# A change to a kernel

A Trainium2 kernel in raw Bass. Each change is traced through the code before it is run; then its result is given, and at the end why.

## The inputs

From the reference program:

~~~python
D_MODEL = 1024
BATCH = 1
SEQ = 256
DEPTH = 2
GLA_HEADS = 4
GLA_DK = 64
GLA_DV = 128
GLA_RANK = 16
GLA_TAU = 16.0
GLA_CHUNK = 64
DIFF_HEADS = 4
DIFF_DH = 64
DIFF_DV = 2 * DIFF_DH
Q_BLOCK = 128
A_QK = GLA_HEADS * GLA_DK
A_V = GLA_HEADS * GLA_DV
B_QK = DIFF_HEADS * 2 * DIFF_DH
B_V = DIFF_HEADS * DIFF_DV
EVEN_IN = 2 * A_QK + 2 * A_V + GLA_RANK + 2 * B_QK + B_V
EVEN_MIX = A_V + B_V
DIL_PATTERNS = ((128, 1), (512, 4), (2048, 16))
DIL_GROUPS = 3
DIL_HEADS = 4
DIL_DH = 128
ODD_IN = DIL_GROUPS * 3 * DIL_HEADS * DIL_DH
ODD_MIX = DIL_HEADS * DIL_DH
D_FF = 2816
CONV_W = 3
EPS = 1e-6
N_EVEN = (DEPTH + 1) // 2
N_ODD = DEPTH // 2
HEAD_DIM = 64
D_MIX = D_MODEL
DN_HEADS = 6
DN_WIDTH = DN_HEADS * HEAD_DIM
FX_HEADS = 6
FX_WIDTH = FX_HEADS * HEAD_DIM
POOL_GROUPS = 4
POOL_WIDTH = D_MIX - DN_WIDTH - FX_WIDTH
POOL_GROUP_DIM = POOL_WIDTH // POOL_GROUPS
POOL_WINDOWS = (2, 4, 8, 16)
CONV_WIDTH = 4
DN_CHUNK = 64
FX_BLOCK = 128
N_EXPERTS = 8
TOP_K = 2
def setup_inputs(seed=0):
    out = dict(first_inputs(seed))
    for name, value in second_inputs(seed + 1).items():
        if name != "x":
            out[name + "_2"] = value
    return out
def setup_inputs(seed=0):
    import zlib
    import numpy as np
    out = dict(_drawn_inputs(seed))
    spreads = {}
    factors = {'ev_gla_gain': 4.326,
     'ev_dq_gain': 3.449,
     'ev_dk_gain': 3.798,
     'ev_lq1': 3.946,
     'ev_lk1': 8.0,
     'ev_diff_gain': 3.469,
     'od_q_gain': 8.0,
     'od_k_gain': 8.0,
     'ffn_conv_b': 4.644,
     'dn_onorm_2': 4.983,
     'fx_qnorm_2': 7.998,
     'fx_knorm_2': 8.0,
     'ev_lk2': 3.254,
     'pool_scale_2': 4.501,
     'norm2_2': 3.708}
    for name, (base, spread) in spreads.items():
        noise = np.random.default_rng([zlib.crc32(name.encode()), seed]).standard_normal(out[name].shape)
        drawn = base * np.exp(spread * noise) if base else spread * noise
        out[name] = __import__('jax').numpy.asarray(drawn.astype(out[name].dtype))
    for name, factor in factors.items():
        out[name] = (out[name] * factor).astype(out[name].dtype)
    return out
~~~

## The kernel

This version passes the check below. Parts that the changes do not touch are left out, as marked.

~~~python
import numpy as np
P = 128
S = 256
NT = S // P
D = 1024
KC = D // P
TW = 256
RING = 6
RAW = 3
SPLIT = 3
HALF = 1024
EPS = 1e-6
NEG = -1e30
D_FF, D_FFE, N_EXP = 2816, 1536, 8
G_FFN = D_FF // TW
G_EXP = D_FFE // TW
PASSES = 2
CH = 64
# ... lines 19 to 25 stand in the diff
M2_SUM_HALVES = {7: (0,), 0: (0, 1), 1: (0, 1), 2: (0, 1), 4: (1,), 5: (0, 1), 6: (0, 1)}
M2_UNITS = (3, 4, 5, 0, 1, 2, 6, 7, 8, 9, 10, 11, 12, 13, 14)
EV_IN, EV_OUT = 13, 4
EV_SEQ = ("ar", "aq", "ak", "ag0", "ag1", "bqk0", "bqk1", "av0", "av1", "bqk2", "bqk3", "bv0", "bv1")
# ... lines 30 to 107 left out
def build(nc, w_dram, x_dram, prm_dram, cst_dram, out_dram, stop=None):
# ... lines 109 to 118 left out
    HTB = nc.alloc_sbuf_tensor("HTB", [P, 2, KC, S], F32R)
    ht_at = nc.sbuf_base - 4 * 2 * KC * S
    htl_at = nc.sbuf_base - 4 * KC * S
    HTH, HTL = HTB[:, 0], HTB[:, 1]
# ... lines 123 to 196 left out
    def sem(name):
        if name not in sems:
            sems[name] = nc.alloc_semaphore(name)
        return sems[name]
# ... lines 201 to 209 left out
    def plan(key, bank, tile=None):
        if tile is None:
            n_full[bank] += 1
            uses[key] = (bank, n_use[bank], full[bank], n_full[bank])
        else:
            uses[key] = (bank, n_use[bank], w_used, tile + 1)
        n_use[bank] += 1
    class Rot:
        def __init__(self, banks):
            self.banks, self.k = banks, 0
        def __call__(self, key, tile=None):
            plan(key, self.banks[self.k % len(self.banks)], tile)
            self.k += 1
    def bank(key):
        return PS[uses[key][0]]
    def await_full(eng, key):
        eng.wait_ge(uses[key][2], uses[key][3])
    def release(ins, key):
        ins.then_inc(free[uses[key][0]], 1)
    def await_free_of(eng, key):
        eng.wait_ge(free[uses[key][0]], uses[key][1] + 1)
    def claim(pe, key):
        b, k = uses[key][:2]
        if k:
            pe.wait_ge(free[b], k)
# ... lines 235 to 237 left out
    def plan_norm(n):
        for b in range(4):
            plan(("norm", n, b), b if n in (1, 3, 5) else 4 + b)
    def plan_y(n, tile):
        for b in range(4):
            plan(("y", n, b), b, tile if b == 3 else None)
    def plan_attn_step(i, name, heads, groups, combine, rot, parts="st"):
# ... lines 245 to 254 left out
    def plan_out_t(name, chunks, rot):
        for j in range((chunks + 1) // 2):
            rot((name, "oT", j))
    def plan_even():
        tiles, rot = Rot([0, 1, 2, 3]), Rot([4, 5, 6, 7])
        for J, name in enumerate(EV_SEQ):
            tiles(("ev", name), BASE["ev_in"] + J)
        scores = lambda h: [("evd", "s", 2 * h, 0), ("evd", "s", 2 * h + 1, 0)]
        for key in [("ev", "la"), ("ev", "kwT"), ("ev", "att", 0), ("ev", "att", 1), ("ev", "ss", 0), ("ev", "ss", 1), *scores(0), *scores(1),
                    ("ev", "kv", 0), ("ev", "kv", 1), ("ev", "kv", 2), ("evd", "t", 0, 0), ("ev", "ss", 2), ("ev", "o", 0),
                    ("evd", "t", 1, 0), ("ev", "o", 1), ("ev", "ss", 3), *scores(2), *scores(3), ("ev", "oT", 0), ("ev", "oT", 1),
                    ("evd", "o", 0), ("evd", "o", 1), ("evd", "t", 2, 0), ("evd", "t", 3, 0)]:
            rot(key)
        plan(("ev", "oT", 2), 7)
        plan(("ev", "oT", 3), 4)
        plan_y("ev", BASE["ev_out"] + EV_OUT - 1)
    def plan_odd():
        t0 = BASE["od_in"]
        rot = Rot([0, 1, 2, 3, 4, 5, 6, 7])
# ... lines 274 to 279 left out
        def plan_heads(what, h, banks):
            for g in range(3):
                plan(("od", what, h, g), banks[g])
# ... lines 283 to 286 left out
        plan(("od", "o", 0), 2)
        plan_heads("t", 1, (6, 0, 1))
        plan_heads("s", 3, (4, 5, 7))
        plan(("od", "o", 1), 6)
        plan_heads("t", 2, (4, 5, 7))
        plan_heads("t", 3, (4, 5, 7))
        plan(("od", "o", 2), 6)
# ... lines 294 to 300 stand in the diff
        for J, jj in enumerate(M2_SEQ):
            tiles((m, "in", jj), t0 + J)
        def pair(what, *s):
# ... lines 304 to 333 left out
        rot((m, "ss", 6))
        step_yx(5)
        pair("qk")
# ... lines 337 to 344 stand in the diff
        rot((m, "kv", 0))
        rot((m, "py"))
        pair_f("t", 0)
# ... lines 348 to 351 left out
        pair_f("t", 1)
        pair_f("s", 2)
        rot((m, "vp", 2))
# ... lines 355 to 362 stand in the diff
    def plan_ffn(n, groups):
        ffn_k0[n] = list(n_use)
        for b in range(4, 8):
# ... lines 366 to 371 left out
    def plan_moe(p):
        if p:
            for b in range(4):
                plan(("y", moe_name[p], b), b)
        rot = Rot([4, 5, 6, 7])
# ... lines 377 to 393 left out
    for st in order:
# ... lines 395 to 402 left out
        elif st[0] == "router":
            plan(("router", "logits"), 4)
            for b in range(4):
                plan(("y", moe_name[0], b), b)
            plan(("router", "place"), 7)
# ... lines 408 to 427 left out
    ev = NS()
    a = Carve()
    ev.arT = a(256)
    ev.T1, ev.MN, ev.B, ev.EB, ev.ENB, ev.EW, ev.QD, ev.KD, ev.KW = [a(512) for _ in range(9)]
    ev.KWT = v3(a(512), 2)
    ev.V = v3(a(1024), 2)
    ev.GG = v3(a(1024), 2)
    ev.ATT = v3(a(1024), 8)
    ev.ST = a(3 * 512).rearrange("p (n c r v) -> p n c r v", n=3, c=2, r=2)
    ev.SQ = v3(a(1024), 2)
    ev.RS = v3(a(1024), 2)
    ev.QK = a(2048).rearrange("p (j c t) -> p j c t", j=4, c=2)
    ev.BV = v3(a(1024), 2)
    ev.SM = a(2 * 384).rearrange("p (u g k) -> p u g k", u=2, g=1)
    ev.EX = a(4 * 384).rearrange("p (u g k) -> p u g k", u=4, g=1)
    ev.OSQ = v3(a(1024), 2)
    ev.WC = a(2 * 384).rearrange("p (u g k) -> p u g k", u=2, g=1)
    ev.PT = a(2 * 384).rearrange("p (u g k) -> p u g k", u=2, g=1)
# ... lines 446 to 453 left out
    od.EX = a(2 * 1152).rearrange("p (u g k) -> p u g k", u=2, g=3)
    a(WL1_AT - a.at)
    od.PT = a(2 * 1152).rearrange("p (u g k) -> p u g k", u=2, g=3)
    od.V += [v3(a(1024), 2)]
    m2 = NS()
# ... lines 459 to 461 left out
    m2.Y = v3(Yf, 9)
    QKNf = a(6 * 256)
    m2.QKN = v3(QKNf, 6)
    m2.QD = v3(a(768), 3)
    KBf = a(768)
    m2.KB = v3(KBf, 3)
    m2.EGB = v3(a(768), 3)
    m2.KBG = v3(a(768), 2)
    m2.KDEC = v3(a(768), 2)
    m2.VB = v3(a(768), 2)
    m2.FQK = v3(a(1536), 6)
    m2.FV = v3(a(768), 2)
    m2.ZG = v3(a(768), 2)
    m2.DEC = quad(a(768))
    m2.ATQ = m2.DEC
    m2.AT = quad(a(768))
    m2.OF = quad(a(768))
    m2.M1 = quad(a(768))
    m2.UI, m2.DI = quad(MX[:, 0:768]), quad(MX[:, 768:1536])
    m2.MB = a(2304).rearrange("p (h k) -> p h k", h=6)
    m2.S = a(768).rearrange("p (b c v) -> p b c v", b=2, c=3)
    m2.SQ = v3(a(1024), 2)
    m2.RS = v3(a(1024), 2)
    m2.XP = v3(a(512), 2)
    m2.PX = v3(a(512), 2)
    m2.OSQ = v3(Yf[:, 1536:2304], 2)
    m2.ROW = HN[0:8, 0, :].rearrange("p (r t) -> p r t", t=256)
    m2.ROW2 = HN[0:8, 1, :].rearrange("p (r t) -> p r t", t=256)
    m2.WT = Yf[:, 0:768].rearrange("p (c t) -> p c t", c=3)
    m2.UU = Yf[:, 768:1536].rearrange("p (t n) -> p t n", t=2)
    m2.SM = QKNf[:, 0:768].rearrange("p (u k) -> p u k", u=2)
    m2.PT = QKNf[:, 768:1536].rearrange("p (u k) -> p u k", u=2)
    m2.EX = KBf.rearrange("p (u k) -> p u k", u=2)
# ... lines 495 to 509 left out
    mo.LG, mo.EX, mo.PB, mo.GATE, mo.POS = [a(16) for _ in range(5)]
# ... lines 511 to 520 left out
    st_mx, st_sum, st_ri = Stats.get(24), Stats.get(24), Stats.get(24)
# ... lines 522 to 537 left out
    def bank4(key, n=4):
# ... lines 539 to 551 left out
    prev_mixer = {"ffn0": "ev", "ffn1": "od", "ffn2": "m0"}
# ... lines 553 to 560 left out
        sl = raw_slot(t)
# ... lines 562 to 564 left out
    mixer_tiles = {"ev": EV_IN + EV_OUT, "od": OD_IN + OD_OUT, "m0": M2_IN + M2_OUT, "m1": M2_IN + M2_OUT}
# ... lines 566 to 701 left out
    def _(pe):
        mm = pe.matmul
        def products(out, wt_first, name, h, wc, act, ac, start, stop):
            for n, (wt, ht) in enumerate(((MWH, HTH), (MWH, HTL), (MWL, HTH)) if wt_first else ((MWH, HTH), (MWL, HTH), (MWH, HTL))):
                w, a = wt[:, h % SPLIT, wc], ht[:, act, ac]
                ins = mm(out, w if wt_first else a, a if wt_first else w, start=(start and n == 0), stop=(stop and n == 2),
                         skip_group_check=True)
# ... lines 709 to 756 left out
        def in_channel_half(name, j, key, hf, units=2):
# ... lines 758 to 796 left out
        def in_channel(name, j, key, units=2):
# ... lines 798 to 802 left out
        def done(ins, key):
            ins.then_inc(uses[key][2], 1)
        def sums(key, sq, sqname, n, mat, o=0, w=512):
# ... lines 806 to 842 left out
        def transposed(name, j, chunks):
            key = (name, "oT", j)
            claim(pe, key)
            for k, c in enumerate(chunks):
                for t in range(NT):
                    ins = pe.transpose(bank(key)[:, k * 256 + t * P:k * 256 + (t + 1) * P], HN[:, t, c * P:(c + 1) * P], ident)
            done(ins, key)
# ... lines 850 to 872 left out
        def even():
# ... lines 874 to 921 left out
            def gla_out(t):
# ... lines 923 to 929 left out
                for n in (2 * t, 2 * t + 1):
# ... lines 931 to 933 left out
                    for c in range(2):
                        ins = mm(bank(key)[half[n % 2], c * 256:(c + 1) * 256], ev.QD[:, c * 256 + n * CH:c * 256 + (n + 1) * CH],
                                 ev.ST[:, n - 1, c].rearrange("p r v -> p (r v)"), start=False, stop=(n == 2 * t + 1 and c == 1),
                                 skip_group_check=True)
# ... lines 938 to 959 left out
            def values(h):
                await_free_of(pe, ("evd", "t", h, 0))
                await_free_of(pe, ("ev", f"bv{h // 2}"))
                for n in range(NT):
# ... lines 964 to 966 left out
                    for kt in range(n + 1):
                        b = n + kt
                        ins = mm(bank(key)[:, h * P:(h + 1) * P], ev.PT[:, h % 2, 0, b * P:(b + 1) * P], ev.BV[:, kt, h * P:(h + 1) * P],
                                 start=(kt == 0), stop=(kt == n))
# ... lines 971 to 991 left out
            for j in range(2):
                await_free_of(pe, ("ev", "oT", j))
# ... lines 994 to 1004 left out
            for j in range(2, 4):
                await_free_of(pe, ("ev", "oT", j))
            for c in (4, 5):
                out_chunk("ev", c, c)
            out_last_tile("ev", EV_OUT, (6, 7))
        def odd():
# ... lines 1011 to 1031 left out
            def turned(h):
                pe.wait_ge(sem("od_w"), 2 * h + 2)
                for g in range(3):
                    key = ("od", "t", h, g)
                    claim(pe, key)
                    for b in range(3):
                        ins = pe.transpose(bank(key)[:, b * P:(b + 1) * P], od.EX[:, h % 2, g, b * P:(b + 1) * P], ident)
                    done(ins, key)
            def values(h):
                key = ("od", "o", h)
                claim(pe, key)
                for g in range(3):
# ... lines 1044 to 1046 left out
                    for kt in range(NT):
                        ins = mm(bank(key)[:, kt * P:256], od.V[g][:, kt, h * P:(h + 1) * P], od.PT[:, h % 2, g, kt * 256:256 + kt * P],
                                 start=(g == 0 and kt == 0), stop=(g == 2 and kt == NT - 1), skip_group_check=True)
# ... lines 1050 to 1093 left out
        def mixer2(m, l):
# ... lines 1095 to 1160 left out
                        key = (m + "f", "s", 2 * g + r)
                        ins = mm(bank(key)[:, o:o + w], m2.FQK[half[r], g, n * P:(n + 1) * P], m2.FQK[half[r], 3 + g, 0:w], start=True, stop=True)
                        if n:
                            done(ins, key)
# ... lines 1165 to 1188 stand in the diff
            def pooled():
                key = (m, "py")
                claim(pe, key)
# ... lines 1192 to 1254 left out
            def state_read(n):
# ... lines 1256 to 1259 left out
                for c in range(3):
                    mm(bank(key)[half[n % 2], c * P:(c + 1) * P], m2.QD[:, c, cols], m2.S[:, n % 2, c, :], start=(c == 0), stop=False,
                       skip_group_check=True)
            def chunk_read(t):
                key = (m, "o", t)
                for c in range(2):
                    for h in range(6):
                        ins = mm(bank(key)[half[c], h * 64:(h + 1) * 64], m2.ATQ[half[c], t, h, :], m2.UU[half[c], t, h * 64:(h + 1) * 64],
                                 start=(t == 0 and c == 0 and h == 0), stop=(h == 5), skip_group_check=True)
                done(ins, key)
            def m2_chunk(c, **flags):
                out_chunk(m, M2_OUT_CHUNKS.index(c), c, **flags)
# ... lines 1272 to 1319 left out
            fx_turn(2)
            state_out(3)
            state_read(3)
# ... lines 1323 to 1345 stand in the diff
        def residual_in(name, banks=range(4)):
            for b in banks:
                claim(pe, ("y", name, b))
                mm(PS[b][:, :], ident, X[:, b // 2, (b % 2) * 512:(b % 2 + 1) * 512], start=True, stop=False, skip_group_check=True)
# ... lines 1350 to 1359 left out
        def moe(p):
# ... lines 1361 to 1402 left out
            def up(gs, i):
# ... lines 1404 to 1407 left out
                for half in range(2):
# ... lines 1409 to 1411 left out
                    for k in range(KC // 2):
                        kk = half * (KC // 2) + k
                        cols = slice(k * 512, (k + 1) * 512)
                        for n, (x, w) in enumerate(((XH, EWH), (XL, EWH), (XH, EWL))):
                            ins = mm(PS[b][:, :], x[:, e % 2, kk, :], w[sl][:, cols], start=(kk == 0 and n == 0), stop=(kk == KC - 1 and n == 2),
                                     skip_group_check=True)
# ... lines 1418 to 1420 left out
            def down(gs, i):
# ... lines 1422 to 1428 left out
                for c in range(2):
                    for n, (gh, w) in enumerate(((GRH, EWH), (GRH, EWL), (GRL, EWH))):
                        for hf in range(2):
                            o = c * D + hf * 512
                            ins = mm(PS[4 + hf][:, :], gh[:, gs % 2, c * P:(c + 1) * P], w[sl][:, o:o + 512],
                                     start=(gs % G_EXP == 0 and c == 0 and n == 0), stop=(gs % G_EXP == G_EXP - 1 and c == 1 and n == 2),
                                     skip_group_check=True)
# ... lines 1436 to 1438 left out
            def last_down():
# ... lines 1440 to 1444 left out
                for hf in range(2):
                    for c in range(2):
                        for n, (gh, w) in enumerate(((GRH, EWH), (GRH, EWL), (GRL, EWH))):
# ... lines 1448 to 1450 left out
                            ins = mm(PS[4 + hf][:, :], gh[:, gs % 2, c * P:(c + 1) * P], w[sl][:, o:o + 512],
                                     start=False, stop=(c == 1 and n == 2), skip_group_check=True)
                    ins.then_inc(w_used if hf else sem("moe_half"), 1)
            def scatter(e, i):
                for b in (4, 5):
                    pe.wait_ge(free[b], k0[b] + e + 1 + 2 * i)
                for t in range(NT):
                    for hf in range(2):
                        for n, y in enumerate((YH[:, hf * 512:(hf + 1) * 512], YL[hf][:, :])):
                            ins = mm(PS[2 * t + hf][:, :], GS[:, t * P:(t + 1) * P], y, start=False, stop=False, skip_group_check=True)
                ins.then_inc(sem("moe_scattered"), 1)
            def last_scatter():
                for hf in range(2):
                    for n, y in enumerate((YH[:, hf * 512:(hf + 1) * 512], YL[hf][:, :])):
# ... lines 1465 to 1468 left out
                        for t in range(NT):
                            ins = mm(PS[2 * t + hf][:, :], GS[:, t * P:(t + 1) * P], y, start=False, stop=(n == 1), skip_group_check=True)
# ... lines 1471 to 1481 left out
        def ffn(name, groups, kind):
# ... lines 1483 to 1488 left out
            def up(gs, i, first=False):
                for half in range(2):
# ... lines 1491 to 1493 left out
                    for c in range(2):
                        b = 4 + 2 * half + c
                        pe.wait_ge(free[b], k0[b] + gs + body * i)
                        for kk in range(KC):
# ... lines 1498 to 1500 left out
                            if parted(gs, i):
                                mm(PS[b][:, 0:256], WH[:, sl, o:o + P], HTH[:, kk, :], start=(kk == 0), stop=False, skip_group_check=True)
                                mm(PS[b][:, 0:256], WH[:, sl, o:o + P], HTL[:, kk, :], start=False, stop=False, skip_group_check=True)
                            else:
                                mm(PS[b][:, :], WH[:, sl, o:o + P], HTB[:, :, kk, :], start=(kk == 0), stop=False, skip_group_check=True)
                            ins = mm(PS[b][:, 0:256], WL[:, sl, o:o + P], HTH[:, kk, :], start=False, stop=(kk == KC - 1),
                                     skip_group_check=True)
                    ins.then_inc(w_used, 1)
            def down(gs, i, j):
# ... lines 1510 to 1517 left out
                for tt in range(NT):
                    for hfs in halves:
                        for c in range(2):
                            for n, (gh, wt) in enumerate(((GHH, WH), (GHH, WL), (GHL, WH))):
                                for hf in hfs:
                                    o = c * D + hf * 512
                                    ins = mm(PS[2 * tt + hf][:, :], gh[:, gs % 2, c, tt * P:(tt + 1) * P], wt[:, sl, o:o + 512],
                                             start=(gs == 0 and c == 0 and n == 0), stop=(last and c == 1 and n == 2),
                                             skip_group_check=True)
# ... lines 1527 to 1562 left out
    def _(act):
        A = act.activation
# ... lines 1565 to 1575 left out
        def last_norm():
            def square(t, h):
                await_free_of(act, ("y", resid_of[7], 2 * t + h))
                cols, part = slice(h * 512, (h + 1) * 512), st_ss[:, 2 * t + h:2 * t + h + 1]
                return A(HN[:, t, cols], X[:, t, cols], ACT.Square, scale=D ** -0.5, accum_out=part)
            def root(t, ins):
# ... lines 1582 to 1584 left out
                ins = A(rs, rs, ACT.Exp, scale=-0.5)
# ... lines 1586 to 1590 left out
            def rows_turned(t):
                key = ("norm", 7, 2 * t)
                await_full(act, key)
                release(A(HT[:, 0:4, t * P:(t + 1) * P], bank4(key), ACT.Copy), key)
# ... lines 1595 to 1603 left out
            for h in range(2):
                cols = slice(h * 512, (h + 1) * 512)
                A(HN[:, 1, cols], X[:, 1, cols], ACT.Copy, scale=st_rs[:, 1:2]).then_inc(sem("hn"), 1)
            normed_hi(1)
        def first_norm():
            act.wait_ge(s_in[0], 16)
            for h in range(2):
                cols, part = slice(h * 512, (h + 1) * 512), st_ss[:, h:h + 1]
                ins = A(HN[:, 0, cols], X[:, 0, cols], ACT.Square, scale=D ** -0.5, accum_out=part)
# ... lines 1613 to 1618 left out
            A(st_rs[:, 0:1], st_rs[:, 0:1], ACT.Exp, scale=-0.5).then_inc(sem("rstd"), 1)
            act.wait_ge(sem("first_sum"), 1)
            link(A(st_rs[:, 1:2], st_ss[:, 2:3], ACT.Ln, scale=1.0 / D, bias=eps))
            A(st_rs[:, 1:2], st_rs[:, 1:2], ACT.Exp, scale=-0.5).then_inc(sem("rstd"), 1)
        def norm(n):
# ... lines 1624 to 1631 left out
            for t in range(NT if n else 0):
                for h in range(2):
                    await_free_of(act, ("y", resid_of[n], 2 * t + h))
                    cols, part = slice(h * 512, (h + 1) * 512), st_ss[:, 2 * t + h:2 * t + h + 1]
                    ins = A(HN[:, t, cols], X[:, t, cols], ACT.Square, scale=D ** -0.5, accum_out=part)
# ... lines 1637 to 1642 left out
                A(rs, rs, ACT.Exp, scale=-0.5).then_inc(sem("rstd"), 1)
# ... lines 1644 to 1646 left out
            if n < 7:
                for c in range(KC):
# ... lines 1649 to 1655 left out
                    A(HTH[:, c, :], bank(("norm", n, b))[:, k * 256:(k + 1) * 256], ACT.Copy,
                      scale=g[:, n * KC + c:n * KC + c + 1]).then_inc(sem("ht_hi"), 1)
# ... lines 1658 to 1664 left out
        def normed_hi(t):
            act.wait_ge(sem("hn"), 2 * (7 * NT + t) + 2)
            A(HNH[:, t, :], HN[:, t, :], ACT.Copy).then_inc(sem("hn_hi"), 1)
        def hi(name, j, i):
            t = BASE[name] + j
            await_raw(act, t, 2 * i)
            if j >= SPLIT:
# ... lines 1672 to 1678 stand in the diff
                    act.wait_ge(sem("od_e"), 4)
                else:
                    await_full(act, ("od", "o", 3))
            A(WH[:, j % SPLIT, :], tile_ap(t), ACT.Copy).then_inc(hi_done, 2)
# ... lines 1683 to 1686 left out
        def hi_half(name, h):
# ... lines 1688 to 1695 left out
            A(MWH[:, h % SPLIT, :], half_ap(name, h), ACT.Copy).then_inc(hi_done, 1)
# ... lines 1697 to 1700 left out
        def rsqrt(key, rs, name, scale, o=0, w=512):
            await_full(act, key)
            release(A(rs[:, o:o + w], bank(key)[:, o:o + w], ACT.Ln, scale=scale, bias=eps), key)
            await_free_of(act, key)
            A(rs[:, o:o + w], rs[:, o:o + w], ACT.Exp, scale=-0.5).then_inc(sem(name), 1)
        def attn_step(i, name, heads, groups, combine, SM, EX, PT, parts="et"):
            if i < heads and "e" in parts:
                for c in range(combine):
# ... lines 1709 to 1717 left out
                    for n, sl in enumerate((slice(0, P), slice(P, 384))):
                        j = 2 * u + n
                        ins = A(EX[:, b, :, sl], SM[:, u % 2, :, sl], ACT.Exp, bias=st_mx[:, j:j + 1],
                                accum_out=st_sum[:, j:j + 1])
                    ins.then_inc(sem(name + "_e"), 1)
            if i >= 1 and "t" in parts:
                for g in range(groups):
                    key = (name, "t", i - 1, g)
                    await_full(act, key)
                    release(A(PT[:, (i - 1) % 2, g, :], bank(key)[:, 0:384], ACT.Copy), key)
# ... lines 1728 to 1730 left out
        def out_norm(name, t, heads, width, sq, sname):
# ... lines 1732 to 1738 left out
            link(A(st_or[:, o], st_o[:, o], ACT.Ln, scale=1.0 / width, bias=eps))
            A(st_or[:, o], st_or[:, o], ACT.Exp, scale=-0.5).then_inc(sem(sname), 1)
        def out_hi(ins):
            ins.then_inc(sem("out_hi"), 1)
        def out_T(name, j):
            key = (name, "oT", j)
            await_full(act, key)
            out_hi(A(HTH[:, 2 * j:2 * j + 2, :].rearrange("p a b -> p (a b)"), bank(key)[:, :], ACT.Copy))
        def m2_out_T(m, j):
            key = (m, "oT", j)
            await_full(act, key)
            c, n = M2_OT[j][0], len(M2_OT[j])
            out_hi(A(HTH[:, c:c + n, :].rearrange("p a b -> p (a b)"), bank(key)[:, 0:256 * n], ACT.Copy))
        def copy_half(dst, key, j):
            await_full(act, key)
            release(A(dst[:, :, j * 256:(j + 1) * 256], v3(bank(key)[:, :], 2), ACT.Copy), key)
        def even():
# ... lines 1756 to 1770 left out
            def exps(h):
                for c in range(2):
# ... lines 1773 to 1776 left out
                    for n, sl in enumerate((slice(0, P), slice(P, 384))):
                        j = 2 * u + n
                        ins = A(ev.EX[:, u % 4, 0, sl], ev.SM[:, u % 2, 0, sl], ACT.Exp, bias=st_mx[:, j:j + 1], accum_out=st_sum[:, j:j + 1])
                    ins.then_inc(sem("evd_e"), 1)
            def turned(h):
                key = ("evd", "t", h, 0)
                await_full(act, key)
                release(A(ev.PT[:, h % 2, 0, :], bank(key)[:, 0:384], ACT.Copy), key)
# ... lines 1785 to 1787 left out
            release(A(ev.arT[0:16, :], bank(key)[0:16, 0:256], ACT.Copy), key)
# ... lines 1789 to 1805 left out
            link(A(ev.T1, ev.T1, ACT.Exp, scale=-1.0))
# ... lines 1807 to 1809 left out
            A(ev.EB, ev.B, ACT.Exp, scale=1.0 / 16)
            A(ev.ENB, ev.B, ACT.Exp, scale=-1.0 / 16).then_inc(sem("ev_a"), 1)
            act.wait_ge(sem("ev_b"), 2)
            A(ev.EW, ev.EW, ACT.Exp, scale=1.0 / 16).then_inc(sem("ev_a"), 1)
# ... lines 1814 to 1819 left out
            kt = ("ev", "kwT")
            await_full(act, kt)
            release(A(ev.KWT.rearrange("p a b -> p (a b)"), bank(kt)[:, :], ACT.Copy), kt)
# ... lines 1823 to 1871 left out
        def odd():
            fd = feed(2)
            def values(g):
                for t in range(NT):
                    key = ("od", "in", 3 * g + 2, t)
                    await_full(act, key)
                    release(A(od.V[g][:, t, :], bank(key)[:, :], ACT.Copy), key)
            def roots(n):
# ... lines 1880 to 1883 left out
                for t in range(NT):
                    o = slice(4 * t, 4 * t + 4)
                    act.wait_ge(sem("od_ss"), 2 * (n - n // 3) + t + 1)
                    link(A(st_or[:, o], st_o[:, o], ACT.Ln, scale=1.0 / 128, bias=eps))
                    A(st_or[:, o], st_or[:, o], ACT.Exp, scale=-0.5).then_inc(sem("od_rs"), 1)
            def gained(n):
                g, k = divmod(n, 3)
                gain = prm("odk") if k else st_gain[:, 1:2]
                for t in range(NT):
# ... lines 1893 to 1895 left out
                    release(A(dst, bank4(key), ACT.Copy, scale=gain), key)
            def exps(h):
                attn_step(h, "od", 4, 3, 1, od.SM, od.EX, od.PT, "e")
            def turned(h):
                attn_step(h + 1, "od", 4, 3, 1, od.SM, od.EX, od.PT, "t")
            def out_hi_of(h):
                await_full(act, ("od", "o", h))
                out_hi(A(HTH[:, h, :], bank(("od", "o", h))[:, 0:256], ACT.Copy))
# ... lines 1904 to 1933 left out
        def mixer2(m, l):
# ... lines 1935 to 1943 left out
            A(RX, abf[0:6, :], ACT.Copy)
            link(A(RA, abf[0:6, :], ACT.Abs, bias=prm(f"dtb{l}")[0:6, :]))
            link(A(RA, RA, ACT.Exp, scale=-1.0))
            A(RA, RA, ACT.Ln, bias=one[0:6, :]).then_inc(ra, 1)
            A(BT, abf[32:38, :], ACT.Copy).then_inc(ra, 1)
            link(A(RC, abf[64:70, :], ACT.Copy))
            link(A(RF, RC, ACT.Abs, bias=prm(f"fb{l}")[0:6, :]))
            link(A(RF, RF, ACT.Exp, scale=-1.0))
# ... lines 1952 to 1967 left out
            def beta():
                act.preload_act_table(ACT.Silu)
                act.wait_ge(ra, 3)
                link(A(BT, BT, ACT.Tanh, scale=0.5))
                A(BT, BT, ACT.Identity, scale=0.5, bias=half1[0:6, :]).then_inc(ra, 1)
            def taps_of(j):
                for u in [u for u in (2 * j, 2 * j + 1) if u < 9]:
                    ins = A(m2.Y[:, u, :], bank((m, "in", j))[:, (u % 2) * 256:(u % 2) * 256 + 256], ACT.Copy, scale=taps[:, u, 3:4])
# ... lines 1976 to 1985 left out
            def row_columns():
# ... lines 1987 to 1989 left out
                A(st_gc[:, :, 0, :], rows[:, :, 0, :], ACT.Copy).then_inc(sem(m + "_gc"), 1)
                A(st_gc[:, :, 1, :], rows[:, :, 3, :], ACT.Copy)
                A(st_tm[:, :, 2, :], rows[:, :, 2, :], ACT.Copy)
# ... lines 1993 to 1999 left out
            def fx_exp(g):
                for h in (2 * g, 2 * g + 1):
                    act.wait_ge(sem(m + "f_mx"), h + 1)
                    if h >= 2:
                        await_full(act, (m + "f", "t", h - 2))
                    for n, sl in enumerate((slice(0, P), slice(P, 384))):
# ... lines 2006 to 2011 stand in the diff
                    await_full(act, key)
                    release(A(m2.PT[:, h % 2, :], bank(key)[:, 0:384], ACT.Copy), key)
            def next_tile(J):
# ... lines 2015 to 2020 left out
            def out_root(t):
                act.wait_ge(sem(m + "_oss"), t + 1)
                o = slice(t * 8, t * 8 + 6)
                link(A(st_or[:, o], st_o[:, o], ACT.Ln, scale=1.0 / 64, bias=eps))
                A(st_or[:, o], st_or[:, o], ACT.Exp, scale=-0.5).then_inc(sem(m + "_ors"), 1)
# ... lines 2026 to 2057 left out
            release(A(m2.FV[:, :, 0:P], v3(bank(key)[:, :], 2)[:, :, P:256], ACT.Copy), key)
# ... lines 2059 to 2077 left out
            release(A(m2.FV[:, :, P:384], v3(bank(key)[:, :], 2), ACT.Copy), key)
            fd(25)
            for t in range(NT):
                key = (m, "u", t)
                await_full(act, key)
                release(A(m2.UU[:, t, :], bank(key)[:, 0:384], ACT.Copy), key)
            key = (m, "in", 11)
            await_full(act, key)
            release(A(m2.XP, v3(bank(key)[:, :], 2), ACT.Copy), key)
            fx_exp(0)
            fd(26)
# ... lines 2089 to 2094 stand in the diff
            ps = prm(f"pscale{l}")
            for c in range(2):
# ... lines 2097 to 2114 stand in the diff
            act.wait_ge(sem("r_mx"), 1)
            for t in range(NT):
                ins = A(mo.EX[:, t * 8:t * 8 + 8], mo.LG[:, t * 8:t * 8 + 8], ACT.Exp, bias=st_mx[:, t:t + 1],
                        accum_out=st_sum[:, t:t + 1])
            ins.then_inc(sem("r_e"), 1)
        def moe(p):
# ... lines 2121 to 2127 left out
            def hi(tile, i):
# ... lines 2129 to 2137 left out
                A(EWH[tile % SPLIT][:, :], tile_ap(w0 + tile), ACT.Copy).then_inc(sem("moe_hi"), 1)
            def stage(e, i):
                A(XH[:, e % 2, :, :], of_expert(mo.XG, e, i), ACT.Copy).then_inc(sem("moe_xh"), 1)
# ... lines 2141 to 2145 left out
            for hf in range(2):
                for c in range(KC):
                    key = ("moe", p, "gx", hf, c)
                    if c % 2 == 0:
                        await_full(act, key)
                        release(A(mo.XG[:, c, 4 * hf:4 * hf + 4, :].rearrange("p e s -> p (e s)"), bank(key)[:, :], ACT.Copy,
                                  scale=g[:, 7 * KC + c:7 * KC + c + 1]), key)
                    if hf and c in MOE_TURN_BEHIND:
# ... lines 2154 to 2156 left out
                        release(A(mo.SELT[:, 2 * j:2 * j + 2, :].rearrange("p e t -> p (e t)"), bank(key)[:, :], ACT.Copy), key)
# ... lines 2158 to 2163 left out
            def expert_out(e, i):
                act.wait_ge(w_used, w0 + moe_tile(G_EXP * e + G_EXP - 1, "down") + 1 + 3 * BODY * i)
                gate = mo.GSL[:, e:e + 1] if isinstance(i, int) else mo.GSL[:, bass.ds(2 * i + e, 1)]
                for hf in range(2):
                    ins = A(YH[:, hf * 512:(hf + 1) * 512], PS[4 + hf][:, :], ACT.Copy, scale=gate)
                ins.then_inc(sem("moe_yh"), 1)
            def group(gs, i):
# ... lines 2171 to 2186 left out
                A(GRH[:, hb, :], PS[b][:, 0:256], ACT.Copy).then_inc(sem("moe_gh"), 1)
# ... lines 2188 to 2191 left out
            for hf in range(2):
# ... lines 2193 to 2196 left out
                A(YH[:, hf * 512:(hf + 1) * 512], PS[4 + hf][:, :], ACT.Copy, scale=mo.GSL[:, N_EXP - 1:N_EXP]).then_inc(sem("moe_yh_last"), 1)
            key = ("y", name, 1)
            await_full(act, key)
            release(A(X[:, 0, 512:1024], PS[1][:, :], ACT.Copy), key)
        def ffn(name, groups, kind):
# ... lines 2202 to 2208 left out
            def low_halves(half, gs, i, first):
# ... lines 2210 to 2212 left out
                for c in range(2):
                    A(ff.U[:, gs % 2, half, c, :], PS[4 + 2 * half + c][:, 256:512], ACT.Copy).then_inc(sem(name + "_low"), 1)
# ... lines 2215 to 2218 left out
            def group(gs, i, first=False):
# ... lines 2220 to 2229 left out
                else:
                    off = PRM["conv0" if name == "ffn0" else "conv1"][0]
                    for half, dst in enumerate((ff.YG, ff.YV)):
# ... lines 2233 to 2239 left out
                        for c in range(2):
# ... lines 2241 to 2244 left out
                            ins = A(dst[:, hb, c, :], src, ACT.Identity, scale=col(2), bias=col(3))
# ... lines 2246 to 2252 left out
                A(GHH[:, hb].rearrange("p c t -> p (c t)"), f(ff.GH[:, hb]), ACT.Copy).then_inc(sem(name + "_gh"), 1)
# ... lines 2254 to 2282 left out
    def _(dve):
# ... lines 2284 to 2379 left out
        def await_out_hi():
            out_parts[0] += 1
            dve.wait_ge(sem("out_hi"), out_parts[0])
# ... lines 2383 to 2395 left out
        def attn_step(i, name, heads, groups, combine, SM, EX, WC, masks, row=None):
# ... lines 2397 to 2434 left out
        def attn_out(name, heads, width, col):
            dve.wait_ge(sem(name + "_e"), heads)
            link(dve.reciprocal(st_ri[:, 0:2 * heads], st_sum[:, 0:2 * heads]))
            for n in range(NT):
                key = (name, "o", n)
                await_full(dve, key)
                o = bank(key)[:, 0:heads * width].rearrange("p (h v) -> p h v", h=heads)
                ri = st_ri[:, 0:2 * heads].rearrange("p (h n) -> p h n", n=2)[:, :, n]
                dst = HN[:, n, col:col + heads * width].rearrange("p (h v) -> p h v", h=heads)
                release(TT(dst, o, bc(ri, 2, width), MUL), key)
        def out_lo(key, c, n):
            await_out_hi()
            flat = lambda x: x[:, c:c + n, :].rearrange("p a b -> p (a b)")
            release(TT(flat(HTL), bank(key)[:, 0:256 * n], flat(HTH).bitcast(F32), SUB), key)
# ... lines 2449 to 2457 left out
        def even():
# ... lines 2459 to 2491 left out
            def combined(h):
# ... lines 2493 to 2495 left out
                link(dve.reciprocal(st_ri[:, 4 * h:4 * h + 4], st_sum[:, 4 * h:4 * h + 4]))
                link(TS(st_rl, st_ri[:, 4 * h + 2:4 * h + 4], st_nlam, None, MUL))
                e = 2 * (h % 2)
                sls = (slice(0, P), slice(P, 384))
                for n, sl in enumerate(sls):
                    ins = TS(ev.EX[:, e + 1, 0, sl], ev.EX[:, e + 1, 0, sl], st_rl[:, n:n + 1], None, MUL)
                link(ins)
                for n, sl in enumerate(sls):
                    ins = STT(ev.WC[:, h % 2, 0, sl], ev.EX[:, e, 0, sl], st_ri[:, 4 * h + n:4 * h + n + 1], ev.EX[:, e + 1, 0, sl], MUL, ADD)
# ... lines 2505 to 2585 left out
        def odd():
# ... lines 2587 to 2589 left out
            def normed(n):
# ... lines 2591 to 2595 left out
                for t in range(NT):
# ... lines 2597 to 2603 left out
                    dve.sem_inc(sem("od_qn"), 1)
            def softmax(h):
                attn_step(h, "od", 4, 3, 1, od.SM, od.EX, None, lambda g: dm[:, g, :])
            def divided(h):
                dve.wait_ge(sem("od_e"), h + 1)
                link(dve.reciprocal(st_ri[:, 2 * h:2 * h + 2], st_sum[:, 2 * h:2 * h + 2]))
                for n, sl in enumerate((slice(0, P), slice(P, 384))):
                    ex = od.EX[:, h % 2, :, sl]
                    TS(ex, ex, st_ri[:, 2 * h + n:2 * h + n + 1], None, MUL).then_inc(sem("od_w"), 1)
            def out_lo_of(h):
                out_lo(("od", "o", h), h, 1)
# ... lines 2615 to 2639 left out
        def mixer2(m, l):
# ... lines 2641 to 2659 left out
            def normed(k):
# ... lines 2661 to 2673 left out
                dve.sem_inc(sem(m + "_nu"), 1)
                if j >= 3:
                    dve.sem_inc(free[uses[key][0]], 1)
            h3 = lambda ap: ap.rearrange("p (h v) -> p h v", h=6)
            offd, identc = v3(cst("offd"), 6), cst("identc")
            def decayed():
                dve.wait_ge(sem(m + "_dec"), 1)
                for r in range(2):
                    key = (m, "kk", r)
# ... lines 2683 to 2689 stand in the diff
                    dve.wait_ge(sem(m + "_of0"), r + 1)
                    TT(of_half(m2.UI, r), over_heads(identc, 3), of_half(m2.OF, r), SUB).then_inc(sem(m + "_ui"), 1)
            def first_inverse():
                for r in range(2):
# ... lines 2694 to 2721 left out
            def fx_softmax(h):
                key = (m + "f", "s", h)
                if h >= 2:
                    dve.wait_ge(sem(m + "f_e"), h - 1)
                await_full(dve, key)
                for n, sl in enumerate((slice(0, P), slice(P, 384))):
                    ins = STT(m2.SM[:, h % 2, sl], bank(key)[:, sl], st_gc[:, n, 1, h:h + 1], m2.MB[:, h, sl], ADD, ADD)
                release(ins, key)
                await_free_of(dve, key)
# ... lines 2731 to 2736 stand in the diff
                us = [u for u in (2 * j, 2 * j + 1) if u < 9]
                last = {}
                for s in (1, 2, 3):
# ... lines 2740 to 2747 left out
                if j < 4:
                    dve.wait_ge(sem(m + "_c1"), j + 1)
                    dve.sem_inc(free[uses[key][0]], 1)
# ... lines 2751 to 2783 left out
            def gated(t):
# ... lines 2785 to 2789 left out
                dve.sem_inc(free[uses[key][0]], 1)
# ... lines 2791 to 2839 left out
            fx_softmax(1)
            for c in range(2):
                key = (m, "w", c)
# ... lines 2843 to 2878 stand in the diff
            key = ("router", "logits")
            await_full(dve, key)
            LG, MASK = mo.LG, mo.MASK
# ... lines 2882 to 2907 left out
            dve.sem_inc(sem("more"), 1)
            select(1)
        def gates():
            t2 = lambda ap: ap.rearrange("p (t e) -> p t e", t=2)
            EX_, PB, MASK = mo.EX, mo.PB, mo.MASK
            dve.wait_ge(sem("r_e"), 1)
            link(dve.reciprocal(st_ri[:, 0:2], st_sum[:, 0:2]))
            link(TT(t2(PB), t2(EX_), bc(st_ri[:, 0:2], 2, 8), MUL))
            link(TT(PB, PB, MASK[:, 0:16], MUL))
            link(dve.tensor_reduce(st_sum[:, 2:4], t2(PB), AX.X, ADD))
            link(dve.reciprocal(st_ri[:, 2:4], st_sum[:, 2:4]))
            link(TT(t2(mo.GATE), t2(PB), bc(st_ri[:, 2:4], 2, 8), MUL))
# ... lines 2920 to 3184 left out
        for half in range(2):
# ... lines 3186 to 3205 left out
~~~

## The check

Each version is built for the chip and then run in the instruction-level simulator with its race detector on. The run must end, and the outputs must be finite and agree with the reference within bounds. A version can fail by a data race, a semaphore race, a deadlock, NaN or inf, wrong values, a read of memory that it has not written, or a refusal by the build. The simulator fills memory that was never written with NaN and refuses most reads of bytes that still belong to an earlier tile. The race detector takes semaphore waits and drains, with what follows from them, as order. Queue order serves between TensorE's matmuls and transposes, except in the row-tile case below; on another engine it does not order a compute instruction's write after an earlier compute instruction's read, whatever the distance. It also counts as data races, when nothing orders them, two engines on one PSUM bank and 32-partition quadrant, reads included; two matmuls from different row tiles of one tiling mode into one bank and quadrant; and two Pool instructions in which different Q7 cores both read or both write the same 16 partitions, the cores being counted from each operand's start partition. A wait on an engine's compute instruction covers its earlier compute instructions. Most reads of SBUF or PSUM bytes last written under another tensor's name are refused, padding included.

## Change 1, to the kernel above

~~~diff
--- before.py
+++ after.py
@@ -19,7 +19,7 @@
 NCH = S // CH
 DN_H, FX_H = 6, 6
 LAMBDA_INIT = 0.8 - 0.6
-M2_OUT_CHUNKS = (6, 7, 4, 5, 3, 2, 0, 1)
+M2_OUT_CHUNKS = (6, 7, 3, 4, 5, 2, 0, 1)
 POOL_WINDOWS = (2, 4, 8, 16)
 M2_SEQ = (7, 0, 1, 2, 3, 8, 9, 4, 5, 6, 10, 11)
 M2_SUM_ORDER = [7, 0, 1, 2, 4, 5, 6]
@@ -294,7 +294,7 @@
         plan(("od", "o", 3), 4)
         plan_y("od", BASE["od_out"] + OD_OUT - 1)
     GD_STEPS = 5
-    M2_OT = [(4, 5), (3,), (0, 1), (2,)]
+    M2_OT = [(0, 1), (2,)]
     def plan_m2(m):
         t0 = BASE[f"{m}_in"]
         tiles, rot = Rot([0, 1, 2, 3]), Rot([4, 5, 6, 7])
@@ -337,8 +337,8 @@
         pair("u")
         pair_f("s", 0)
         pair("w")
-        for n in range(NT):
-            plan((m + "f", "o", n), 2 + n)
+        for g in range(2):
+            plan((m + "f", "o", g), 2 + g)
         for t in range(NT):
             plan((m, "o", t), 4 + t)
         rot = Rot([0, 1, 6, 7])
@@ -355,8 +355,9 @@
         rot((m, "kv", 2))
         pair_f("t", 2)
         rot((m, "vp", 3))
-        rot = Rot([6, 7])
-        for j in range(4):
+        rot((m + "f", "o", 2))
+        rot = Rot([7, 6])
+        for j in range(len(M2_OT)):
             rot((m, "oT", j))
         plan_y(m, BASE[f"{m}_out"] + M2_OUT - 1)
     ffn_k0 = {}
@@ -1165,24 +1166,22 @@
             def fx_turn(g):
                 for h in (2 * g, 2 * g + 1):
                     key = (m + "f", "t", h)
-                    pe.wait_ge(sem(m + "f_e"), h + 1)
+                    pe.wait_ge(sem("fx_divided"), FX_H * l + h + 1)
                     claim(pe, key)
                     for b in range(3):
                         ins = pe.transpose(bank(key)[:, b * P:(b + 1) * P], m2.EX[:, h % 2, b * P:(b + 1) * P], ident)
                     done(ins, key)
             def fx_values(g):
+                key = (m + "f", "o", g)
+                claim(pe, key)
                 for h in (2 * g, 2 * g + 1):
                     await_free_of(pe, (m + "f", "t", h))
-                    for n in range(NT):
-                        key = (m + "f", "o", n)
-                        if h == 0:
-                            claim(pe, key)
-                        for kt in range(n + 1):
-                            b = n + kt
-                            ins = mm(bank(key)[:, h * 64:(h + 1) * 64], m2.PT[:, h % 2, b * P:(b + 1) * P], m2.FV[:, kt, h * 64:(h + 1) * 64],
-                                     start=(kt == 0), stop=(kt == n))
-                        if h == FX_H - 1:
-                            done(ins, key)
+                for kt in range(NT):
+                    for r in range(2):
+                        h = 2 * g + r
+                        ins = mm(bank(key)[half[r], kt * P:256], m2.FV[:, kt, h * 64:(h + 1) * 64], m2.PT[:, r, kt * 256:256 + kt * P],
+                                 start=(kt == 0), stop=(kt == NT - 1), skip_group_check=True)
+                done(ins, key)
             def sums_of(i):
                 k, hv = M2_SUM_ORDER.index(i), M2_SUM_HALVES[i]
                 sums((m, "ss", i), m2.SQ[:, k % 2, :], m + "_sq", k + 1, blk64, 256 * hv[0], 256 * len(hv))
@@ -1323,23 +1322,19 @@
             fx_values(2)
             await_free_of(pe, (m, "vp", 3))
             chunk_read(1)
-            for n in range(NT):
-                await_free_of(pe, (m + "f", "o", n))
-            for j in range(2):
-                transposed(m, j, M2_OT[j])
             await_free_of(pe, (m, "pz"))
             m2_chunk(6, first=True)
             m2_chunk(7)
+            for g in range(2):
+                await_free_of(pe, (m + "f", "o", g))
+                m2_chunk(3 + g)
             for t in range(NT):
                 await_free_of(pe, (m, "o", t))
-            for j in range(2, 4):
+            for j in range(len(M2_OT)):
                 transposed(m, j, M2_OT[j])
-            for j in range(2):
-                await_free_of(pe, (m, "oT", j))
-            m2_chunk(4)
+            await_free_of(pe, (m + "f", "o", 2))
             m2_chunk(5)
-            m2_chunk(3)
-            for j in range(2, 4):
+            for j in range(len(M2_OT)):
                 await_free_of(pe, (m, "oT", j))
             m2_chunk(2)
             out_last_tile(m, M2_OUT, M2_OUT_CHUNKS[-2:])
@@ -1672,7 +1667,7 @@
                 act.wait_ge(w_used, t - SPLIT + 1 + 2 * RAW * i)
             else:
                 if prev_mixer[name] != "od":
-                    await_full(act, (prev_mixer[name], "oT", 3))
+                    await_full(act, (prev_mixer[name], "oT", 3 if prev_mixer[name] == "ev" else len(M2_OT) - 1))
                 elif j == 0:
                     await_full(act, ("od", "tr", 7, 1))
                 elif j == 1:
@@ -2006,6 +2001,17 @@
                         j = 2 * h + n
                         ins = A(m2.EX[:, h % 2, sl], m2.SM[:, h % 2, sl], ACT.Exp, bias=st_mx[:, j:j + 1], accum_out=st_sum[:, j:j + 1])
                     ins.then_inc(sem(m + "f_e"), 1)
+            def fx_divided(g):
+                for h in (2 * g, 2 * g + 1):
+                    act.wait_ge(sem("fx_ri"), FX_H * l + h + 1)
+                    for n, sl in enumerate((slice(0, P), slice(P, 384))):
+                        j = 2 * h + n
+                        ins = A(m2.EX[:, h % 2, sl], m2.EX[:, h % 2, sl], ACT.Copy, scale=st_ri[:, j:j + 1])
+                    ins.then_inc(sem("fx_divided"), 1)
+            def fx_out_hi(g):
+                key = (m + "f", "o", g)
+                await_full(act, key)
+                out_hi(A(HTH[:, 3 + g, :], bank(key)[:, 0:256], ACT.Copy))
             def fx_turned(g):
                 for h in (2 * g, 2 * g + 1):
                     key = (m + "f", "t", h)
@@ -2089,6 +2095,7 @@
             key = (m, "py")
             await_full(act, key)
             release(A(m2.PX.rearrange("p a b -> p (a b)"), bank(key)[:, :], ACT.Copy), key)
+            fx_divided(0)
             fx_turned(0)
             key = (m, "pz")
             await_full(act, key)
@@ -2097,18 +2104,22 @@
                 ins = A(HTH[:, 6 + c, :], bank(key)[:, c * 256:(c + 1) * 256], ACT.Copy, scale=ps[:, c:c + 1])
             out_hi(ins)
             fx_exp(1)
+            fx_divided(1)
+            fx_out_hi(0)
             fx_turned(1)
             out_square(0)
             fx_exp(2)
+            fx_divided(2)
             out_root(0)
+            fx_out_hi(1)
             fx_turned(2)
             out_square(1)
             out_root(1)
-            for j in range(2):
-                m2_out_T(m, j)
+            fx_out_hi(2)
+            fd(27)
+            m2_out_T(m, 0)
             fd(28)
-            for j in range(2, 4):
-                m2_out_T(m, j)
+            m2_out_T(m, 1)
             fd(31)
             ffn_ahead(m)
         def router():
@@ -2683,7 +2694,6 @@
                     await_full(dve, key)
                     release(TT(of_half(m2.AT, r), bank_half(key), of_half(m2.DEC, r), MUL), key)
                     await_free_of(dve, key)
-                    dve.sem_inc(sem(m + "_at"), 1)
                 for r in range(2):
                     TT(of_half(m2.OF, r), of_half(m2.AT, r), over_heads(offd[:, 0, :], 3), MUL).then_inc(sem(m + "_of0"), 1)
                 for r in range(2):
@@ -2731,6 +2741,12 @@
                 for n, sl in enumerate((slice(0, P), slice(P, 384))):
                     ins = dve.tensor_reduce(st_mx[:, 2 * h + n:2 * h + n + 1], m2.SM[:, h % 2, sl], AX.X, MAX, negate=True)
                 ins.then_inc(sem(m + "f_mx"), 1)
+            def fx_shares(g):
+                for h in (2 * g, 2 * g + 1):
+                    dve.wait_ge(sem(m + "f_e"), h + 1)
+                    dve.reciprocal(st_ri[:, 2 * h:2 * h + 2], st_sum[:, 2 * h:2 * h + 2]).then_inc(sem("fx_ri"), 1)
+            def fx_out_lo(g):
+                out_lo((m + "f", "o", g), 3 + g, 1)
             def convolved(j):
                 key = (m, "in", j)
                 dve.wait_ge(sem(m + "_c0"), j + 1)
@@ -2843,36 +2859,41 @@
                 await_full(dve, key)
                 wt = m2.WT.rearrange("p g (t c i) -> p c t g i", t=2, c=2)[:, c]
                 release(dve.tensor_copy(wt, bank_half(key)), key)
+            fx_shares(0)
             state(0)
             fd(26)
             new_values(1)
             fx_softmax(2)
             fx_softmax(3)
             state(1)
+            fx_shares(1)
             key = (m, "pz")
             await_out_hi()
             ps = prm(f"pscale{l}")
             for c in range(2):
                 ins = STT(HTL[:, 6 + c, :], bank(key)[:, c * 256:(c + 1) * 256], ps[:, c:c + 1], HTH[:, 6 + c, :].bitcast(F32), MUL, SUB)
             release(ins, key)
+            fx_out_lo(0)
             fx_softmax(4)
             new_values(2)
             fx_softmax(5)
+            fx_shares(2)
             out_sums(0)
             state(2)
             dve.wait_ge(sem(m + "_z"), 1)
             zg = m2.ZG.rearrange("p t (h v) -> p (t h) v", v=64)
             link(TT(zg, zg, bc(prm(f"onorm{l}"), 1, 12), MUL))
             gated(0)
+            fx_out_lo(1)
             new_values(3)
-            attn_out(m + "f", 6, 64, 384)
             out_sums(1)
             gated(1)
-            for j in range(2):
+            fx_out_lo(2)
+            fd(27)
+            for j in range(len(M2_OT)):
                 out_lo((m, "oT", j), M2_OT[j][0], len(M2_OT[j]))
-            fd(28)
-            for j in range(2, 4):
-                out_lo((m, "oT", j), M2_OT[j][0], len(M2_OT[j]))
+                if j == 0:
+                    fd(28)
             fd(31)
             resid(m)
         def router():
~~~

### Trace

**Step 1. Inventory, in diff order.**
- `M2_OUT_CHUNKS` becomes (6,7,3,4,5,2,0,1).
- `M2_OT` shrinks to [(0,1),(2,)].
- `plan_m2`: keys `(m+"f","o",g)` on banks 2 and 3. `o,2` is appended to Rot([0,1,6,7]). The oT keys use banks 7 and 6.
- PE `fx_turn` waits `fx_divided`. `fx_values` writes a transposed result, one key per head pair.
- PE tail: chunks 6, 7, 3, 4, then two oT transposes, then 5, 2 and the last two.
- ACT `hi`: the oT index becomes `len(M2_OT) - 1` for m mixers.
- ACT: new `fx_divided`, `fx_out_hi`; the calls and feeds move.
- DVE: `_at` increment removed; new `fx_shares`, `fx_out_lo`; `attn_out` dropped; `fd(27)` added.

**Step 2. Is the new product the same arithmetic?**
Old form: PT block `b = n + kt` times FV. New form: `m2.FV[:, kt, h*64:(h+1)*64]` is stationary and `m2.PT[:, r, kt*256:256+kt*P]` moves.
- kt=0: PT columns 0:256 (blocks 0, 1) go to output columns 0:256, which is n=0 and n=1.
- kt=1: PT columns 256:384 (block 2) go to output columns 128:256, which is n=1. The widths are 256 and 128 on both sides.

Head h=2g+r lands on partitions 64r of chunk 3+g. Old column 384+64h equals 128(3+g)+64r, for example h=5: 704 = 5·128+64. PT slot r equals h%2. The layout is the same.

**Step 3. Do the start flags clear each other's bits?**
The order is (kt0,r0) start, (kt0,r1) start, (kt1,r0), (kt1,r1). r=0 writes quadrants 0 and 1, r=1 writes quadrants 2 and 3. The Trainium skill's page on PSUM says the clear covers the bank times only the quadrants written. The second start leaves r=0's bits set, and the kt=1 matmuls accumulate on columns 128:256. All four contract over 128 rows, so these are column tiles and not different row tiles.

**Step 4. Is the division right, and ordered?**
EX has queries on partitions, and `st_sum[:, 2h+n]` is the row sum of slice n. `scale=st_ri[:, j:j+1]` with j=2h+n matches it. A per-partition scale on a Copy is a legal ScalarE operand.

For h=0: ACT exp increments `f_e` to 1. DVE waits `f_e >= 1`, takes the reciprocal of columns 0:2 and sets `fx_ri` to 1. ACT waits `fx_ri >= 1`, rewrites EX in place and increments `fx_divided`. PE waits `FX_H*l + h + 1` = 1. The ACT read of EX after its own write is ordered through DVE. For m1, h=5: both waits are 12, after six increments in m0 and six in m1. Each semaphore has one incrementing engine, so no other increment can satisfy the wait.

EX slot reuse: exp of h=2 awaits `t,0` full, so the transposes have read the slot, and they followed the division.

**Step 5. Does PT reuse race?**
`fx_turned(1)` overwrites PT[0:2] after `t,2` is full. That covers `fx_values(0)` only if it is earlier in PE's order than `fx_turn(1)`. Those call positions are left out and not altered. The new `fx_values` reads the same PT slots and sits at the same calls.

**Step 6. Do the out_hi counts match?**
ACT increments: pz, o0, o1, o2, oT0, oT1. DVE `await_out_hi` calls: pz, `fx_out_lo(0)`, `(1)`, `(2)`, oT0, oT1. They are equal and in the same order. DVE reads the bank after ACT's read, and the release follows DVE's read, so no two engines share a bank.

HTH[:, 3] was input to the projections. ACT writes it after `pz` work in its own queue and after `await_full` of o0; chunks 6 and 7 were already overwritten at `pz`. PE's input projections are earlier than the matmul producing o0, whose value path needs the "in" tiles. This holds.

**Step 7. Bank plan for o2.**
The plan gives t2 pair, vp3, o2. PE runs `fx_turn(2)`, `state_out(3)`, `state_read(3)`, `fx_values(2)`, the same order. In a rotation of four, the three slots before o2 are t4, t5 and vp3, so o2 reuses the bank of `kv,2`. Its consumer is presumably DVE `state(2)`, which stands before `gated(0)` and needs nothing from o2. If o2 sits in bank 6 or 7, an oT claim waits for `fx_out_lo(2)`, which precedes both out_lo of oT. If it sits in 0 or 1, the y claim waits for the same release.

**Step 8. Cycles among the queues?**
- DVE `fx_shares(0)` waits ACT `fx_exp(0)`, which needs softmax 0 and 1; `fx_softmax(1)` is already issued.
- DVE `fx_out_lo(0)` precedes softmax 4. ACT reaches `fx_out_hi(0)` after `fx_divided(1)`, fed by `fx_shares(1)`, which is earlier. PE `fx_values(0)` needs `fx_turned(0)`, also earlier.
- DVE `fx_shares(2)` waits exp 4 and 5, which need softmax 4 and 5 (before it) and t2, t3 full, which need `fx_divided` 4. ACT also runs `out_square(0)` first; it needs chunk_read(0), not state(2).
- DVE `fx_out_lo(1)` precedes `new_values(3)`. ACT `fx_out_hi(1)` follows `out_root(0)`, fed by `out_sums(0)`. Nothing there needs `new_values(3)`.
- `fx_values(2)` needs `fx_turned(2)`, then chunk_read(1), `out_square(1)`, `out_sums(1)`, `out_root(1)`, `fx_out_hi(2)`. No cycle.

**Step 9. Feeds.**
Out halves are 24..31 if 12 input tiles make 24 halves: 24 is chunk 6, 25 is 7, 26 is 3, 27 is 4, 28 is 5, 29 is 2. With three slots, half 27 needs chunk 6 done. PE runs chunk 6 after chunk_read(1) and the y claims, all met by releases before `fd(27)`. Chunk 4 consumes half 27 before the transposes, and `fd(27)` on both engines stands before the oT work, so the added feed is required and present. Half 28 needs chunk 7, done. Half 31 needs chunk 5, which PE issues before awaiting the oT releases and after o2's release. No cycle.

**Step 10. y banks against o0 and o1.**
`m2_chunk(6, first=True)` writes banks 0 to 3 and no longer follows `await_free_of` of o0 and o1. `residual_in` has `claim(pe, ("y", name, b))`, and `plan_y` comes after the o plans, so its count includes their release. The body of `out_chunk` is left out; the start of the y group needs that claim.

**Step 11. Remaining places.**
oT1 full comes after every PE read of m2 buffers and both HN transposes, so ffn2's weight writes are still covered. `st_ri` slots 0:12 are not reused within a mixer. The `_at` increment has no printed waiter; hidden lines could hold one, as could a hidden `oT` index 3 in `moe`. DVE `fx_out_lo` subtracts one PSUM input and one SBUF input, which is legal.

**Step 12. Weighing.**
No printed line yields a fault. The riskiest new access is PE's chunk 6 write into banks 2 and 3 without the old explicit waits, closed by the claim that starts the y group in `out_chunk`. The in-place EX division is closed by `fx_ri` and `fx_divided`. What is left is unseen waiters on `_at` or `oT` 3. The forecast is a pass.

Verdict before the run: it passes the check (chance of passing: 84 in 100).

### Result

The version passed the check. It also gave the right result on a Trainium2 chip.

## Why change 1 passed

A near version deadlocked:

~~~text
DeadlockException: Deadlock detected!
simulate(): machine quiescent with 37 timeline(s) still parked — deadlock:
  core 0 I-11300: parked on SemWait { wait: SyncWait { sync_type: semaphore, id: 114, ant_name: Some("bank_full7"), wait_mode: sem_ge_imm, wait_value: Some(35), wait_reg: None }, receive_overhead_ns: 8 }
  core 0 I-14622: parked on SemWait { wait: SyncWait { sync_type: semaphore, id: 201, ant_name: Some("out_hi"), wait_mode: sem_ge_imm, wait_value: Some(13), wait_reg: None }, receive_overhead_ns: 7 }
[cut]
~~~

From that version to this one:

~~~diff
--- before.py
+++ after.py
@@ -2117,4 +2117,5 @@
             out_root(1)
             fx_out_hi(2)
+            fd(27)
             m2_out_T(m, 0)
             fd(28)
@@ -2889,4 +2890,5 @@
             gated(1)
             fx_out_lo(2)
+            fd(27)
             for j in range(len(M2_OT)):
                 out_lo((m, "oT", j), M2_OT[j][0], len(M2_OT[j]))
~~~

The tightest place is the PE tail. It runs `m2_chunk(3 + g)` for g = 0, 1 before `transposed(m, j, M2_OT[j])`. In `M2_OUT_CHUNKS`, chunk 4 is now at index 3, so with 24 input halves it reads half 27. The first transpose, `oT` 0 on bank 7 by `Rot([7, 6])`, is issued only after that chunk. Both feeding engines must therefore stage half 27 before they wait on anything from `oT` 0. `fd(27)` does this on ACT before `m2_out_T(m, 0)`, and on DVE before the `out_lo` loop. Half 27 reuses the slot of half 24 (`SPLIT = 3`), freed by chunk 6, which stands earlier on PE.

The near version lacks exactly these two lines, so half 27 comes only with `fd(28)`, after the `oT` 0 work. ACT is then likely the one parked on `bank_full7` >= 35, the `oT` 0 result. DVE is likely parked on `out_hi` >= 13: eight from the first two mixers, if the left-out calls give four each, then `pz` and three `fx_out_hi`, then `oT` 0. PE cannot reach the transpose without half 27, which closes the cycle. The message names the semaphores, not the engines; the rule, that queues run in order and cannot pass a wait, comes from the code and the message.

The trace in hindsight. The forecast was right. Step 9 decided it: half 27 feeds chunk 4, its slot is freed by chunk 6, and "the added feed is required and present", which the near run confirms. Step 12 ranked chunk 6's write into banks 2 and 3 as the riskiest access, while the fault shown next door was the feed of Step 9. Steps 5, 7 and 10 leaned on left-out lines: the places of the `fx_values` calls, the reader of `kv` 2 ("presumably"), and the start of `out_chunk`. The pass settles these for the check, along with the doubts about a hidden waiter on `_at` or on `oT` 3. The separate chip run gave the right result.

To carry over. When output chunks are moved ahead of a transpose, map each chunk to its weight half and check that every feeding engine stages that half before its first wait on the transpose's result.
